# A change to a kernel

A Trainium2 kernel in raw Bass. Each change is traced through the code before it is run; then its result is given, and at the end why.

## The inputs

From the reference program:

~~~python
D_MODEL = 1024
BATCH = 1
SEQ = 2048
DEPTH = 1
D_MIX = D_MODEL
ATTN_WIDTH = D_MIX // 2
SSM_WIDTH = D_MIX - ATTN_WIDTH
QK_NOPE_DIM = 128
QK_ROPE_DIM = 64
V_HEAD_DIM = 128
N_ATTN_HEADS = ATTN_WIDTH // V_HEAD_DIM
Q_RANK = D_MODEL // 4
KV_RANK = D_MODEL // 8
ROPE_THETA = 10000.0
Q_BLOCK = 128
SSM_GROUP_CH = 16
SSM_GROUPS = SSM_WIDTH // SSM_GROUP_CH
SSM_STATE = 64
DT_MIN = 1e-3
DT_MAX = 1e-1
EPS = 1e-6
SPLITS = (Q_RANK, KV_RANK, QK_ROPE_DIM, ATTN_WIDTH, SSM_WIDTH, SSM_WIDTH)
D_IN = sum(SPLITS)
CTX_LEN = 256
GRID_W = 64
HEAD_DIM = 64
ATTN_HEADS = 8
ATTN_KV_HEADS = 2
GQA_GROUP = ATTN_HEADS // ATTN_KV_HEADS
RET_HEADS = 4
RET_QK_DIM = 64
RET_V_DIM = 128
ATTN_WIDTH_2 = ATTN_HEADS * HEAD_DIM
RET_WIDTH = RET_HEADS * RET_V_DIM
MIX_WIDTH = ATTN_WIDTH_2 + RET_WIDTH
PROJ_SIZES = (ATTN_WIDTH_2, ATTN_KV_HEADS * HEAD_DIM, ATTN_KV_HEADS * HEAD_DIM,
              RET_HEADS * RET_QK_DIM, RET_HEADS * RET_QK_DIM, RET_WIDTH, RET_WIDTH)
N_GROUPS = 4
def setup_inputs(seed=0):
    out = dict(first_inputs(seed))
    for name, value in second_inputs(seed + 1).items():
        if name != "x":
            out[name + "_2"] = value
    return out
def setup_inputs(seed=0):
    import zlib
    import numpy as np
    out = dict(_drawn_inputs(seed))
    spreads = {}
    factors = {'s5_lam_re': 64.0,
     'b_glu': 8.0,
     'ctx_2': 4.735,
     'c_ctx_2': 4.066,
     'b_ada_2': 6.044,
     'norm1_g_2': 5.173,
     'attn_q_norm_2': 8.0,
     'attn_k_norm_2': 8.0,
     'ret_gn_g_2': 8.0,
     'ret_gn_b_2': 8.0,
     'norm2_g_2': 4.031,
     'moe_b_grp_2': 8.0,
     'moe_b_exp_2': 27.973}
    for name, (base, spread) in spreads.items():
        noise = np.random.default_rng([zlib.crc32(name.encode()), seed]).standard_normal(out[name].shape)
        drawn = base * np.exp(spread * noise) if base else spread * noise
        out[name] = jnp.asarray(drawn.astype(out[name].dtype))
    for name, factor in factors.items():
        out[name] = (out[name] * factor).astype(out[name].dtype)
    return out
~~~

## The kernel

This version passes the check below. Parts that the changes do not touch are left out, as marked.

~~~python
import math
from contextlib import ExitStack
import numpy as np
import concourse.bass as bass
from concourse import mybir
F32 = mybir.dt.float32
I32 = mybir.dt.int32
F32R = mybir.dt.float32r
ALU = mybir.AluOpType
ACT = mybir.ActivationFunctionType
AX_X = mybir.AxisListType.X
ds = bass.ds
P = 128
BANK = 512
# ... lines 15 to 113 left out
def project_u(nc, I, D, C, E):
# ... lines 115 to 122 left out
    with ExitStack() as ctx:
# ... lines 124 to 148 left out
        pT = [k.ps(f"pT{b}") for b in range(2)]
        pU = [k.ps(f"pU{b}") for b in range(2)]
        pG = [k.ps(f"pG{b}") for b in range(2)]
# ... lines 152 to 154 left out
        S = {n: k.sem(n) for n in names}
# ... lines 156 to 162 left out
        def _(sp):
# ... lines 164 to 188 left out
            sp.dma_start(C["ident"][:], I["ident"]).then_inc(C["loaded"], 16)
# ... lines 190 to 236 left out
        def _(pe):
            def transposed(t):
# ... lines 239 to 243 left out
                for c in range(KC):
                    tr = pe.transpose((pG if t == 1 else pT)[c // 4][:, (c % 4) * P:(c % 4 + 1) * P], X[t % 2][:, c * P:(c + 1) * P], C["ident"][:])
                    if c % 4 == 3:
                        tr.then_inc(S["hT_ps"], 1)
            def products(g, piece, bank, done):
                for m in range(2):
                    out, cols = bank[:, m * GW:(m + 1) * GW], slice(m * P, (m + 1) * P)
# ... lines 251 to 263 left out
            for g in range(NGR):
                pe.wait_ge(S["h_high"], GT * (g + 1))
                for piece in range(PIECES):
                    if g == 0 and piece == 0:
                        pe.wait_ge(S["w_high_dve"], 1)
                    elif g == 0:
                        pe.wait_ge(S["w_high"], piece)
                    else:
                        pe.wait_ge(S["u_copied" if piece < 2 else "gs_copied"], 2 * (g - 1) + piece % 2 + 1)
# ... lines 273 to 278 stand in the diff
                b = t % 2
                act.wait_ge(x_loaded[b], 16 * (t // 2 + 1))
                act.activation(square[:], X[b][:], ACT.Square, accum_out=ssq[b][:]).then_inc(S["ssq_done"], 1)
                act.wait_ge(S["ssq_done"], t + 1)
                act.activation(std[b][:], ssq[b][:], ACT.Sqrt, bias=C["eps"][:], scale=1 / DM).then_inc(S["std_ready"], 1)
            def gained(t):
                g, half = t // GT, t % GT
                if t >= 2:
                    act.wait_ge(S["h_low"], t)
                hf, turned = (HF1, pG) if t == 1 else (HF[:], pT)
# ... lines 289 to 301 left out
            def gates_copied(g, n):
# ... lines 303 to 305 left out
                act.activation(GS[g % 2][:, 2 * n:2 * n + 2, :].rearrange("p m t -> p (m t)"), pG[n][:], ACT.Copy).then_inc(S["gs_copied"], 1)
# ... lines 307 to 517 left out
def project_z(nc, I, D, C, E):
    with ExitStack() as ctx:
# ... lines 520 to 549 left out
        pA, pB, pE, pF, pV, pK, pQ, pR = (k.ps(f"p{n}") for n in "ABEFVKQR")
# ... lines 551 to 554 left out
        S = {n: k.sem(n) for n in names}
# ... lines 556 to 648 left out
        def _(pe):
            def latent(i):
# ... lines 651 to 655 left out
                for c in range(KC):
                    pe.matmul(pA[:, 0:ZC], high_of(i, c), ZH[:, c, :], start=c == 0, stop=False)
                for c in range(KC):
                    pe.matmul(pA[:, 0:ZC], high_of(i, c), ZL[:, c, :], start=False, stop=False)
                if i % GT == 0 and g < OWN:
                    pe.wait_ge(hl_loaded[g % 2], 16 * ((OWN + 1 - g) // 2))
                for c in range(KC):
                    mm = pe.matmul(pA[:, 0:ZC], low_of(i, c), ZH[:, c, :], start=False, stop=c == KC - 1)
# ... lines 664 to 678 left out
            def latent_turned(i):
# ... lines 680 to 682 left out
                for c in range(3):
                    tr = pe.transpose(pE[:, c * P:(c + 1) * P], Z[i % 2][:, c * P:(c + 1) * P], C["ident"][:])
# ... lines 685 to 711 left out
            def rope_turned(i):
# ... lines 713 to 717 left out
                for c in range(2):
                    tr = pe.transpose(pR[:, c * P:(c + 1) * P], QRO[i % 2][:, 2 * c:2 * c + 2, :].rearrange("p h d -> p (h d)"), C["ident"][:])
                tr.then_inc(S["qrT_ps"], 1)
                pe.transpose(pR[:, 2 * P:3 * P], KRO[i % 2][:].rearrange("p a d -> p (a d)"), C["ident"][:]).then_inc(S["krT_ps"], 1)
# ... lines 722 to 728 left out
                    gate(i - 1)
                if i:
                    heads(i - 1)
                if i == 1:
                    gate(0)
            latent_turned(NT - 1)
            rope_turned(NT - 2)
# ... lines 736 to 741 stand in the diff
                b = i % 2
                act.wait_ge(S["z_ready"], i + 1)
                act.activation(square[:, 0:QR], Z[b][:, 0:QR], ACT.Square, accum_out=zss[b][:, 0:1])
                act.activation(square[:, QR:QR + KVR], Z[b][:, QR:QR + KVR], ACT.Square, accum_out=zss[b][:, 1:2]).then_inc(S["zss_done"], 1)
                act.wait_ge(S["zss_done"], i + 1)
                act.activation(zstd[b][:, 0:1], zss[b][:, 0:1], ACT.Sqrt, bias=C["eps"][:], scale=1 / QR)
                act.activation(zstd[b][:, 1:2], zss[b][:, 1:2], ACT.Sqrt, bias=C["eps"][:], scale=1 / KVR).then_inc(S["zstd_ready"], 1)
            def latent_copied(i):
                act.wait_ge(S["mmA"], i + 1)
                act.activation(Z[i % 2][:], pA[:, 0:ZC], ACT.Copy).then_inc(S["z_ready"], 1)
# ... lines 752 to 756 left out
            def rope_copies(i):
# ... lines 758 to 761 left out
                act.activation(QRT[b][:].rearrange("p h t -> p (h t)"), pR[:, 0:2 * P], ACT.Copy).then_inc(S["qrT_copied"], 1)
                act.activation(KRT[b][:], pR[:, 2 * P:3 * P], ACT.Copy).then_inc(S["krT_copied"], 1)
# ... lines 764 to 769 left out
            def heads_copied(i):
# ... lines 771 to 773 left out
                for bank, dst, made, done in ((pF, QN[b], "qn_ps", "qn_copied"), (pV, VB[b], "v_ps", "v_copied"), (pK, KN[b], "kn_ps", "kn_copied")):
                    act.wait_ge(S[made], i + 1)
                    out = dst[:] if dst is VB[b] else dst[:].rearrange("p h t -> p (h t)")
                    act.activation(out, bank[:], ACT.Copy).then_inc(S[done], 1)
# ... lines 778 to 813 left out
        def _(dve):
# ... lines 815 to 902 left out
            for i in range(2, NT):
                first, last = steps_before(i), steps_before(i + 1)
                latent_rope(i)
                for n in range(first, first + 3):
                    if n == 0:
                        dve.wait_ge(S["ga_low"], 2)
                    table_step(n // STEPS, n % STEPS)
                query_rope(i - 1)
                for n in range(first + 3, last):
# ... lines 912 to 917 stand in the diff
NROWS = 4
ROW = 256
def attention(nc, I, C, D, M, stage, copied, heads, dv, key_tiles, scale, nope, key_sets, sets_of_head, value_parts, parts_of_head, load_query,
              query_dmas, values, out):
    with ExitStack() as ctx:
        k = Kit(nc, ctx, stage, C["spent"])
        nk = key_tiles * P
# ... lines 925 to 937 left out
        pS = k.ps("pS", (P, banks, BANK))
        pT = [k.ps(f"pT{b}") for b in range(2)]
        pO = k.ps("pO")
# ... lines 941 to 961 left out
        S = {n: k.sem(n) for n in names}
# ... lines 963 to 1057 left out
        def _(pool):
# ... lines 1059 to 1102 left out
            def tile(t):
                low_queries(Tile(t.i + 1, 1 - t.b, t.n + t.b))
                pool.wait_ge(S["q_split"], t.i + 2)
                modulation(t)
                row(t)
            tiles(pool, NT - 1, tile, last=2)
            modulation(tile_at(NT - 1))
# ... lines 1110 to 1115 stand in the diff
                if g == 0 and h == 0:
                    pe.wait_ge(S["q_split"], t.i + 1)
                if g == 0 and t.first:
                    pe.wait_ge(S["k_split"], sets_of_head(h) - 1)
                    pe.wait_ge(S["k_split_dve"], sets_of_head(h))
                if not (t.first and h == 0):
                    pe.wait_ge(S["p_ready"], (u - 1) * banks + g + 1)
# ... lines 1123 to 1127 left out
                for n, (q, keys) in enumerate(products):
                    mm = pe.matmul(pS[:, g, 0:m * P], q[:, h, :], keys[:, g * BANK:g * BANK + m * P],
# ... lines 1130 to 1136 left out
            def turn(t, h, b, g):
# ... lines 1138 to 1141 left out
                for j in range(groups[g][1]):
                    x = PR[b][:, (4 * g + j) * P:(4 * g + j + 1) * P]
                    tr = pe.transpose(pT[g % 2][:, j * P:(j + 1) * P], x, C["ident"][:])
                tr.then_inc(S["t_ps"], 1)
            def apply(t, h, g):
# ... lines 1147 to 1153 left out
                for j in range(groups[g][1]):
                    jj = 4 * g + j
                    mm = pe.matmul(pO[:, 0:dv], PT[:, jj, :], values(V, h, jj), start=jj == 0, stop=jj == key_tiles - 1)
# ... lines 1157 to 1186 left out
                            of_unit_before(between[g], t, h)
                    if h == 1 and not t.first:
                        modulation(t.before())
                if not t.first:
                    row(t.before())
            tiles(pe, NT, tile)
            modulation(tile_at(NT - 1))
# ... lines 1194 to 1199 stand in the diff
                u = unit(t, h)
                for g in act_moves:
                    m = groups[g][1]
                    act.wait_ge(S["t_ps"], u * banks + g + 1)
                    act.activation(PT[:, 4 * g:4 * g + m, :].rearrange("p a b -> p (a b)"), pT[g % 2][:, 0:m * P], ACT.Copy).then_inc(S["act_moved"], 1)
            def exps(t, h, b):
                u = unit(t, h)
# ... lines 1207 to 1209 left out
                for g, m in groups:
                    act.activation(PR[b][:, g * BANK:g * BANK + m * P], pS[:, g, 0:m * P], ACT.Exp, bias=bias[b][:], scale=scale,
# ... lines 1212 to 1229 left out
        def _(dve):
            def maximum(t, h, b, g):
                u = unit(t, h)
                dve.wait_ge(S["s_ps"], u * banks + g + 1)
                dve.tensor_reduce(maxima[b][:, g:g + 1], pS[:, g, 0:groups[g][1] * P], AX_X, ALU.max).then_inc(S["maxima_ready"], 1)
# ... lines 1235 to 1240 left out
            def move(t, h, g):
# ... lines 1242 to 1244 left out
                dve.tensor_copy(PT[:, 4 * g:4 * g + m, :].rearrange("p a b -> p (a b)"), pT[g % 2][:, 0:m * P]).then_inc(S["dve_moved"], 1)
            def finish(t, h, b):
# ... lines 1247 to 1255 left out
                dve.tensor_scalar(OB[t.b][:, h * dv:(h + 1) * dv], pO[:, 0:dv], inverse[b][:], None, ALU.mult).then_inc(S["o_ready"], 1)
# ... lines 1257 to 1355 left out
def s5(nc, I, D, C, M):
    HD2 = 2 * HG
    with ExitStack() as ctx:
# ... lines 1359 to 1370 left out
        pW = [k.ps(f"pW{b}") for b in range(2)]
        pX = [k.ps(f"pX{b}") for b in range(4)]
        pY = [k.ps(f"pY{b}") for b in range(2)]
        names = """d_loaded zeroed w_ps w_moved L_ready s_ps turned summed scanned products_1 products_2 y_ps y_moved skip_ready k_ready""".split()
        S = {n: k.sem(n) for n in names}
# ... lines 1376 to 1456 left out
        def _(pe):
# ... lines 1458 to 1460 left out
            def prepare(h):
                b = h % RING
                pe.wait_ge(t_loaded[b], 32 * (h // RING + 1))
                for j in range(4):
                    n = USES * h + j
                    weights_free(n)
                    for g in range(HG):
                        w = eight((TV, TU)[j // 2][b], ("Bf", "Bb")[j % 2], g, 1 - j % 2)
                        w = pe.transpose(pW[n % 2][:, g * P:(g + 1) * P], w, C["ident"][:])
                    w.then_inc(S["w_ps"], 1)
                for j in range(2):
                    n = USES * h + 4 + j
                    weights_free(n)
                    for g in range(HG):
                        start_of_b = TV[b][:, TABLES.index(("Bf", "Bb")[j]), g, T8 * (1 - j), :]
                        w = pe.matmul(pW[n % 2][0:GC, g * P:(g + 1) * P], start_of_b, eight(TV[b], ("Cf", "Cb")[j], g, j), start=True, stop=True)
                    w.then_inc(S["w_ps"], 1)
            def states(h, j):
# ... lines 1479 to 1485 left out
                pe.matmul(pX[n % 4][:, 0:NCH], WB[b][:, j, :], x, start=True, stop=True)
                pe.matmul(pX[n % 4][:, NCH:2 * NCH], WB[b][:, HD2 + j, :], x, start=True, stop=True).then_inc(S["s_ps"], 1)
# ... lines 1488 to 1511 left out
            for h in range(TURNS):
# ... lines 1513 to 1520 left out
                    for g in range(HG):
                        within(h, g)
                        across(h, g)
                else:
                    for g in range(0, HG, 2):
                        within(h, g)
                    for g in range(HG):
# ... lines 1528 to 1533 stand in the diff
                b = h % 2
                for j in range(USES):
                    n = USES * h + j
                    act.wait_ge(S["w_ps"], n + 1)
                    if j == 0 and h >= 2:
                        act.wait_ge(S["s_ps"], HD2 * (h - 1))
                    if j == 4 and h >= 2:
                        act.wait_ge(L_dma[b], 32 * T8 * (h // 2))
                    if j < 4:
                        out, src = WB[b][:, HG * j:HG * j + HG, :], pW[n % 2][:]
                    else:
                        out, src = KS[b][:, HG * (j - 4):HG * (j - 3), :], pW[n % 2][0:GC, :]
# ... lines 1546 to 1566 left out
        def _(dve):
            def scan(h):
# ... lines 1569 to 1572 left out
                for j in range(HD2):
                    n = HD2 * h + j
                    dve.wait_ge(S["s_ps"], n + 1)
                    dve.tensor_tensor(R1[:, j, :], pX[n % 4][:, 0:NCH], COS[b][:, j, :], ALU.mult)
                    dve.tensor_tensor(R2[:, j, :], pX[n % 4][:, NCH:2 * NCH], SIN[b][:, j, :], ALU.mult).then_inc(S["turned"], 1)
# ... lines 1578 to 1594 left out
            dve.tensor_tensor(skip[:], bcast(C["ident"][0:GC, 0:GC].unsqueeze(1), shape), bcast(d_col[0:GC, :].unsqueeze(2), shape), ALU.mult).then_inc(S["skip_ready"], 1)
# ... lines 1596 to 1602 left out
def mix_1(nc, I, D, C, M):
    with ExitStack() as ctx:
# ... lines 1605 to 1625 left out
        pG, pN, pTr = k.ps("pG"), k.ps("pN"), k.ps("pTr")
# ... lines 1627 to 1630 left out
        S = {n: k.sem(n) for n in names}
# ... lines 1632 to 1794 left out
        def _(act):
# ... lines 1796 to 1803 left out
            def tile(t):
# ... lines 1805 to 1814 left out
                for m in range(SM):
                    s = act.activation(th2[:, m, :], pG[:, m * P:(m + 1) * P], ACT.Tanh, bias=half_b[:, m:m + 1], scale=0.5)
# ... lines 1817 to 1842 left out
            load_states(act, 0, range(SM // 2, SM))
            act.wait_ge(early["small_loaded"], 32)
            act.wait_ge(early["out_loaded"], 16)
            weights_high(range(SM))
            gelu_tanh(tile_at(0))
            for i in range(NT):
                tile(tile_at(i))
# ... lines 1850 to 1855 stand in the diff
                    return WH[:, c, :]
                def product(x, w, chunks, first=False, last=False):
                    for h in range(2):
                        for c in chunks:
                            mm = pe.matmul(pM[:, h, :], x[b][:, c, :], w(c)[:, h * BANK:(h + 1) * BANK],
                                           start=first and c == chunks[0], stop=last and c == chunks[-1])
                    return mm
# ... lines 1863 to 1877 left out
            def tile(t):
# ... lines 1879 to 1882 left out
                for m in range(SM):
                    for c in range(SM):
                        mm = pe.matmul(pG[:, m * P:(m + 1) * P], w_glu[:, c, m * P:(m + 1) * P], v[:, c, :], start=c == 0, stop=c == SM - 1)
# ... lines 1886 to 1893 left out
                for c in range(SM):
                    tr = pe.transpose(pTr[:, c * P:(c + 1) * P], tha[:, c, :], C["ident"][:])
# ... lines 1896 to 1907 left out
def project_2(nc, I, D, C, M):
    with ExitStack() as ctx:
# ... lines 1910 to 1928 left out
        pT = [k.ps(f"pT{b}") for b in range(2)]
        pZ = [k.ps(f"pZ{b}") for b in range(5)]
        pR = k.ps("pR")
        names = """weights_loaded turn ssq_done std_ready rstd_ready h_ready hT_ps hT_ready z_ps zq_moved zk_moved zr_moved v_moved g_tanh g_moved
            hss_done hsd_ready hr_ready zn_ready roped tr_ps tr_moved sq_ready rope_1 kr_moved w_high w_split hT_full hT_low v_stored t_stored""".split()
        S = {n: k.sem(n) for n in names}
# ... lines 1935 to 1956 left out
        def banks_of(t):
            return {1: (512, 768), 2: BANKS2[2], 3: BANKS2[3]} if is_ctx(t) else dict(enumerate(BANKS2))
        def made(t, n):
            return 5 * NT + 3 * (t.i - NT) + n if is_ctx(t) else 5 * t.i + n + 1
        def turns_before(i):
            return 3 * i - 2 * of_context(i)
        def v_stores_before(i):
# ... lines 1964 to 1969 stand in the diff
        @block.sync
        def _(sp):
            wait = waiting_sp(sp, S["turn"])
            sp.sem_inc(S["v_stored"], 16 * V_STORES)
            sp.sem_inc(S["t_stored"], 16 * T_STORES)
            def load_x(i, b, ctx_tile=False):
                src = I["ctx"][(i - NT) * P:(i - NT + 1) * P, :] if ctx_tile else D["x1"][ds(i * P, P), :]
# ... lines 1977 to 2008 left out
                if not t.first:
                    store(t.before())
            tiles(sp, NT, tile, last=3)
            for i in range(NT, NTT):
                tile(tile_at(i))
            store(tile_at(NTT - 1))
            sp.wait_ge(S["v_stored"], v_stores_before(NTT))
# ... lines 2016 to 2021 stand in the diff
                pe.wait_ge(S["tr_moved"], turns_before(i) + 1)
                for n in (1,) if is_ctx(t) else range(3):
                    cols = ((0, 4), (4, 5), (5, 9))[n]
                    bank = (pR, pT[0], pT[1])[n]
                    for m in range(*cols):
                        at = (m - cols[0]) * P
                        tr = pe.transpose(bank[:, at:at + P], ZR[:, 2 * m:2 * m + 2, :].rearrange("p h d -> p (h d)"), C["ident"][:])
                    tr.then_inc(S["tr_ps"], 1)
            def transposed(t):
# ... lines 2031 to 2034 left out
                for c in range(KC):
                    tr = pe.transpose(pT[c // 4][:, (c % 4) * P:(c % 4 + 1) * P], X[b][:, c * P:(c + 1) * P], C["ident"][:])
# ... lines 2037 to 2054 left out
                    for c in range(KC):
                        mm = pe.matmul(pZ[n][:, 0:hi - lo], HL[b][:, c, :], WH[:, c, lo:hi], start=False, stop=c == KC - 1)
                    mm.then_inc(S["z_ps"], 1)
                    if n == 3 and not is_last(t):
                        transposed(after(t))
                    if n == 2 and not t.first:
                        turned(t.before())
# ... lines 2062 to 2067 stand in the diff
                i, b = t.i, t.b
                act.wait_ge(x_loaded[b], 16 * t.n + 16)
                if not t.first:
                    act.wait_ge(S["hT_low"], i)
                act.activation(HF[:].rearrange("p a b -> p (a b)"), X[b][:], ACT.Square, accum_out=ssq[b][:]).then_inc(S["ssq_done"], 1)
                act.wait_ge(S["ssq_done"], i + 1)
                act.activation(std[b][:], ssq[b][:], ACT.Sqrt, bias=C["eps"][:], scale=1 / DM).then_inc(S["std_ready"], 1)
            def modulate(t):
                i, b = t.i, t.b
                who = 1 if is_ctx(t) else 0
                for half in range(2):
                    act.wait_ge(S["hT_ps"], 2 * i + half + 1)
                    for c in range(4 * half, 4 * half + 4):
                        a = act.activation(HF[:, c, :], pT[half][:, (c % 4) * P:(c % 4 + 1) * P], ACT.Identity,
# ... lines 2082 to 2106 left out
            def moves(t):
                for at, n in enumerate((1,) if is_ctx(t) else range(3)):
# ... lines 2109 to 2113 left out
                    act.activation(dst.rearrange("p a b -> p (a b)"), (pR, pT[0], pT[1])[n][:, 0:width], ACT.Copy).then_inc(S["tr_moved"], 1)
# ... lines 2115 to 2220 left out
def attention_2(nc, I, C, D, M):
# ... lines 2222 to 2234 left out
    with ExitStack() as ctx:
# ... lines 2236 to 2254 left out
        pA = [k.ps(f"pA{b}", (P, 2, BANK)) for b in range(2)]
        pB = [k.ps(f"pB{b}") for b in range(2)]
        pO = [k.ps(f"pO{b}") for b in range(2)]
# ... lines 2258 to 2260 left out
        S = {n: k.sem(n) for n in names}
# ... lines 2262 to 2296 left out
        def _(pool):
# ... lines 2298 to 2308 left out
                pool.wait_ge(S["k_high"], g + 1)
                pool.tensor_tensor(KL[g][HD:P, :], KX[g][HD:P, :], KH[g][HD:P, :].bitcast(F32), ALU.subtract).then_inc(S["k_split"], 1)
            pool.wait_ge(S["k_split"], HKV)
            k.clear_spent(pool)
            for t in range(STEPS):
                if t % KT2 not in BY_VECTOR:
                    pool.wait_ge(S["p_high"], t + 1)
# ... lines 2316 to 2321 stand in the diff
                    if r == NG2:
                        pe.wait_ge(S["row_ready"], u + 1)
                    else:
                        pe.wait_ge(S["maxed"], u * NG2 + r + 1)
            def scores_for_max(u, r):
                i, g = divmod(u, HKV)
                h, lo, hi = GROUPS[r]
# ... lines 2329 to 2334 left out
                for at in range(lo, hi, BANK):
                    n = min(BANK, hi - at)
                    mm = pe.matmul(pA[c % 2][:, (at - lo) // BANK, 0:n], QA1[i % 2][:, g * G4 + h, :], KH[g][:, at:at + n], start=True, stop=True)
                mm.then_inc(S["max_ps"], 1)
            def max_to_row(u):
# ... lines 2340 to 2342 left out
                for h in range(G4):
                    tr = pe.transpose(pA[c % 2][0:1, 0, h * P:(h + 1) * P], top[u % 2][:, h:h + 1], C["ident"][:])
# ... lines 2345 to 2358 left out
            def apply(t):
# ... lines 2360 to 2368 left out
                pe.matmul(pO[u % 2][:], VH[:, j, g, :], high, start=first, stop=False)
                pe.matmul(pO[u % 2][:], VL[:, j, g, :], high, start=False, stop=False)
# ... lines 2371 to 2374 left out
                pe.matmul(pO[u % 2][:], VH[:, j, g, :], low, start=False, stop=last).then_inc(S["o_ps"], 1)
# ... lines 2376 to 2378 left out
            for t in range(STEPS):
                u, j = divmod(t, KT2)
                scores(t)
                if u + 1 < UNITS:
                    if j < NG2:
                        scores_for_max(u + 1, j)
                    elif j == NG2 + 2:
                        max_to_row(u + 1)
                if t >= LAG:
# ... lines 2388 to 2393 stand in the diff
                c = u * TURNS + NG2
                i, g = divmod(u, HKV)
                act.wait_ge(S["row_ps"], u + 1)
                if u < 2 * HKV:
                    act.wait_ge(S["q_zeros"], 2)
                else:
                    act.wait_ge(S["s_ps"], (u - 2 * HKV + 1) * KT2)
                act.activation(QA2[i % 2][0:1, g * G4:(g + 1) * G4, :].rearrange("p h t -> p (h t)"), pA[c % 2][0:1, 0, :], ACT.Copy).then_inc(S["row_ready"], 1)
# ... lines 2402 to 2442 left out
        def _(dve):
# ... lines 2444 to 2462 left out
            def maximum(u, r):
# ... lines 2464 to 2466 left out
                src = pA[c % 2][:].rearrange("p a b -> p (a b)")[:, 0:hi - lo]
# ... lines 2468 to 2479 left out
            def finish(u):
                i, g = divmod(u, HKV)
                o = pO[u % 2]
# ... lines 2483 to 2526 left out
def retention(nc, I, D, C, M):
    with ExitStack() as ctx:
        k = Kit(nc, ctx, "r", C["spent"])
        NTT = NT + NC2
        GRP = NT // 4
# ... lines 2532 to 2546 left out
        pX = [k.ps(f"pX{b}") for b in range(2)]
        pO = [k.ps(f"pO{b}") for b in range(GRP)]
        names = """loaded_n k_zeros step kz_ready u_ps u_moved s_ps s_moved qx_ready states_run states_ready o_ps normed
            stats_ready std_ready out_ready quarter_stats quarter_std quarter_shift quarter_out k_loaded""".split()
        S = {n: k.sem(n) for n in names}
# ... lines 2552 to 2626 left out
        def _(act):
# ... lines 2628 to 2638 left out
            def states_moved(h):
# ... lines 2640 to 2642 left out
                act.activation(SR[:, 0, :], pX[turn_u(h, 0) % 2][:, 0:RV], ACT.Copy).then_inc(S["u_moved"], 1)
                for j in range(GRP):
                    act.wait_ge(S["u_ps"], (1 + GRP) * h + j + 2)
                    src = pX[turn_u(h, j + 1) % 2][:].rearrange("p (a b) -> p a b", a=4)
# ... lines 2647 to 2653 left out
            def normalised(h):
# ... lines 2655 to 2659 left out
                for n in range(NT):
                    a = act.activation(O[h % 2][:, n, :], pO[n // 4][:, n % 4 * RV:(n % 4 + 1) * RV], ACT.Identity,
# ... lines 2662 to 2668 left out
            def quarter_normalised(q):
# ... lines 2670 to 2673 left out
                for n in range(4 * q, 4 * q + 4):
                    a = act.activation(O[h % 2][:, n, :], pO[n // 4][:, n % 4 * RV:(n % 4 + 1) * RV], ACT.Identity,
# ... lines 2676 to 2691 left out
        def _(dve):
# ... lines 2693 to 2702 left out
            def decayed(h):
                for j in range(GRP):
                    dve.wait_ge(S["s_ps"], GRP * h + j + 1)
                    dve.tensor_tensor(ST[:, 4 * j:4 * j + 4, :], pX[turn_s(h, j) % 2][:].rearrange("p (a b) -> p a b", a=4),
                                      bcast(DT[:, h:h + 1, :], [P, 4, P]), ALU.mult).then_inc(S["s_moved"], 1)
            def statistics(h):
                for n in range(NT):
                    if n % 4 == 0:
                        dve.wait_ge(S["o_ps"], GRP * h + n // 4 + 1)
                    last = dve.bn_stats(stats[:, n, :], pO[n // 4][:, n % 4 * RV:(n % 4 + 1) * RV])
# ... lines 2713 to 2728 left out
            def quarter_statistics(q):
                dve.wait_ge(S["o_ps"], GRP * (HR - 1) + q + 1)
                for n in range(4 * q, 4 * q + 4):
                    last = dve.bn_stats(stats[:, n, :], pO[n // 4][:, n % 4 * RV:(n % 4 + 1) * RV])
# ... lines 2733 to 2758 left out
                quarter_statistics(q)
                if q:
                    quarter_shifts(q - 1)
                if q >= 2:
                    quarter_gated(q - 2)
            quarter_shifts(GRP - 1)
            quarter_gated(GRP - 2)
# ... lines 2766 to 2771 stand in the diff
                    if r < 1 + GRP:
                        pe.wait_ge(S["u_moved"], (1 + GRP) * h + r + 1)
                    else:
                        pe.wait_ge(S["s_moved"], GRP * h + r - GRP)
            def products(h):
                v = V[h % 2]
                pe.wait_ge(S["kz_ready"], h + 1)
                values_known(pe, h)
                free(turn_u(h, 0))
                for c in range(NC2):
                    mm = pe.matmul(pX[turn_u(h, 0) % 2][:, 0:RV], KZ[:, NT + c, :], v[:, NT + c, :], start=c == 0, stop=c == NC2 - 1)
                mm.then_inc(S["u_ps"], 1)
                for j in range(GRP):
                    free(turn_u(h, j + 1))
                    for n in range(4 * j, 4 * j + 4):
                        mm = pe.matmul(pX[turn_u(h, j + 1) % 2][:, n % 4 * RV:(n % 4 + 1) * RV], KZ[:, n, :], v[:, n, :], start=True, stop=True)
                    mm.then_inc(S["u_ps"], 1)
            def scores(h, j):
                free(turn_s(h, j))
                for n in range(4 * j, 4 * j + 4):
                    tok = slice(n * P, (n + 1) * P)
                    mm = pe.matmul(pX[turn_s(h, j) % 2][:, n % 4 * P:(n % 4 + 1) * P], K_[:, tok], Q[h % 2][:, tok], start=True, stop=True)
                mm.then_inc(S["s_ps"], 1)
            def outputs(h):
# ... lines 2796 to 2798 left out
                for j in range(GRP):
# ... lines 2800 to 2802 left out
                    for n in range(4 * j, 4 * j + 4):
                        o = pO[j][:, n % 4 * RV:(n % 4 + 1) * RV]
# ... lines 2805 to 2827 left out
def mix_2(nc, I, D, C, M):
    with ExitStack() as ctx:
# ... lines 2830 to 2844 left out
        pT = k.ps("pT")
        pH = [k.ps(f"pH{b}") for b in range(2)]
        pM, pL = [k.ps(f"pM{b}", (P, 2, BANK)) for b in range(2)], k.ps("pL")
        names = """weights_loaded turn ct_ps ct_ready m_ps gated x2_ready ssq_done std_ready rstd_ready xh_ready h_ps h_ready l_ps l_moved a_high a_split ct_split scaled shift_moved""".split()
        S = {n: k.sem(n) for n in names}
        loaded, a_loaded, x_loaded, stored = ([k.sem(f"{n}{b}") for b in range(2)] for n in ("loaded", "a_loaded", "x_loaded", "stored"))
        block = ctx.enter_context(nc.Block())
        def is_last(t):
# ... lines 2853 to 2858 stand in the diff
        @block.sync
        def _(sp):
            wait = waiting_sp(sp, S["turn"])
            for b in range(2):
                sp.sem_inc(stored[b], 32)
            def load(t):
                b = t.b
# ... lines 2866 to 2893 left out
                    if not (isinstance(t.i, int) and t.i == NT - 1):
                        load_x(Tile(t.i + 1, 1 - t.b, t.n + t.b))
                if not (isinstance(t.i, int) and t.i >= NT - 2):
                    wait(S["a_split"], t.i + 1)
                    load_attention(Tile(t.i + 2, t.b, t.n + 1))
            tiles(sp, NT, tile, last=3)
            store(tile_at(NT - 1))
            for b in range(2):
# ... lines 2902 to 2907 stand in the diff
                    pe.wait_ge(S["h_ready"], 2 * t.i)
                for c in range(KC):
                    tr = pe.transpose(pH[c // 4][:, (c % 4) * P:(c % 4 + 1) * P], XH[t.b][:, c * P:(c + 1) * P], C["ident"][:])
                    if c % 4 == 3:
                        tr.then_inc(S["h_ps"], 1)
            def logits(t):
                pe.wait_ge(S["h_ready"], 2 * t.i + 2)
# ... lines 2915 to 2918 left out
                for c in range(KC):
                    mm = pe.matmul(pL[:, 0:NL], HT[:, c, :], w_r[:, c, :], start=c == 0, stop=c == KC - 1)
                mm.then_inc(S["l_ps"], 1)
            def branches_transposed(t):
# ... lines 2923 to 2926 left out
                for c in range(RW // P):
                    tr = pe.transpose(pT[:, c * P:(c + 1) * P], RT[b][:, c * P:(c + 1) * P], C["ident"][:])
# ... lines 2929 to 2958 left out
        def _(act):
# ... lines 2960 to 2965 left out
            def branches_moved(t):
# ... lines 2967 to 2972 left out
                act.activation(CH[b][:, QA // P:KC, :].rearrange("p a b -> p (a b)"), pT[:], ACT.Copy).then_inc(S["ct_ready"], 1)
# ... lines 2974 to 2990 left out
        def _(dve):
            def branches_split(t):
# ... lines 2993 to 2997 left out
                dve.tensor_tensor(low, pT[:], high.bitcast(F32), ALU.subtract).then_inc(S["ct_split"], 1)
# ... lines 2999 to 3022 left out
            def logits(t):
                dve.wait_ge(S["l_ps"], t.i + 1)
                dve.tensor_tensor(M["logits"][:, ds(t.i, 1), :], pL[:, 0:NL].unsqueeze(1), b_r[:].unsqueeze(1), ALU.add).then_inc(S["l_moved"], 1)
# ... lines 3026 to 3033 left out
def dispatch(nc, I, D, C, M):
    with ExitStack() as ctx:
# ... lines 3036 to 3056 left out
        pw, pt, ps, pb = k.ps("pw"), k.ps("pt"), k.ps("ps"), k.ps("pb")
        names = """loaded exp1_in exp1 exp2_in exp2 step chosen ranks first_known tokens_in rows_in listed cleared
            matrices experts_in experts_ps slots_ready""".split()
        S = {n: k.sem(n) for n in names}
# ... lines 3061 to 3079 left out
        def _(act):
            act.wait_ge(M["constants_loaded"], 16 * len(DISPATCH_CONSTANTS))
            act.activation(ones_r[:], C["ones"][:], ACT.Copy)
            act.activation(not_below[:], upper[:], ACT.Copy, bias=-1.0).then_inc(S["matrices"], 1)
            act.wait_ge(S["exp1_in"], 1)
            act.activation(g1[0][:], g1[0][:], ACT.Exp).then_inc(S["exp1"], 1)
            act.wait_ge(S["exp2_in"], 1)
# ... lines 3087 to 3092 stand in the diff
            pe.matmul(pt[:], ones_r[:], m, start=True, stop=True)
            pe.matmul(pw[:], not_below[:], m, start=True, stop=True).then_inc(S["ranks"], 1)
            pe.wait_ge(S["experts_in"], 1)
            pe.transpose(pb[0:1, 0:P], expert_of[:], C["ident"][:]).then_inc(S["experts_ps"], 1)
            pe.wait_ge(S["tokens_in"], 1)
            for q in range(4):
                pe.wait_ge(S["rows_in"], q + 1)
# ... lines 3100 to 3105 stand in the diff
            tt = lambda out, a, b, op: do(dve.tensor_tensor(out, a, b, op))
            dve.wait_ge(M["constants_loaded"], 16 * len(DISPATCH_CONSTANTS))
            def first_of(out, values, top, rev, scratch, n):
                shape = [P, NT, n]
                tt(scratch, values, bcast(top.unsqueeze(2), shape), ALU.is_equal)
                tt(scratch, scratch, bcast(rev[:].unsqueeze(1), shape), ALU.mult)
                do(dve.tensor_reduce(s1["w"][:], scratch, AX_X, ALU.max))
# ... lines 3113 to 3159 left out
            do(dve.tensor_copy(blk[0:1, :], pb[0:1, 0:NBT]))
            dve.tensor_copy(M["block_expert"][0:1, :], blk[0:1, :]).then_inc(S["first_known"], 1)
            tt(place[:], pw[:].rearrange("p (t e) -> p t e", e=NE), upto[:].rearrange("p e t -> p t e"), ALU.add)
# ... lines 3163 to 3194 left out
def experts(nc, I, D, C, M, block):
    with ExitStack() as ctx:
# ... lines 3197 to 3207 left out
        pT = k.ps("pT", (P, 2, BANK))
        pG, pU, pH = k.ps("pG"), k.ps("pU"), k.ps("pH")
        pD = k.ps("pD", (P, 2, BANK))
        names = "turn t_ps xt_high xt_low g_ps u_ps th_ready silu_ready hh_ready ht_ps ht_high ht_low d_ps y_ready".split()
        S = {n: k.sem(n) for n in names}
# ... lines 3213 to 3270 left out
        def _(pe):
            def transposed(t):
                pe.wait_ge(x_loaded[t.b], 16 * t.n + 16)
                for c in range(KC):
                    tr = pe.transpose(pT[:, c // 4, (c % 4) * P:(c % 4 + 1) * P], XG[t.b][:, c * P:(c + 1) * P], C["ident"][:])
                tr.then_inc(S["t_ps"], 1)
            def gate_up(t, bank, n, x, w, first=False, last=False):
                for c in range(KC):
                    mm = pe.matmul(bank[:], x[t.b][:, c, :], w[n][:, c * DE:(c + 1) * DE], start=first and c == 0, stop=last and c == KC - 1)
                return mm
            def hidden_transposed(t):
                pe.wait_ge(S["hh_ready"], t.i + 1)
                for c in range(KD):
                    tr = pe.transpose(pH[:, c * P:(c + 1) * P], HH[:, c, :], C["ident"][:])
# ... lines 3285 to 3301 left out
            def tile(t):
# ... lines 3303 to 3307 left out
                gate_up(t, pG, "gate", XH, WH, first=True)
# ... lines 3309 to 3312 left out
                gate_up(t, pG, "gate", XL, WH)
                pe.wait_ge(w_low["gate"], i + 1)
                gate_up(t, pG, "gate", XH, WL, last=True).then_inc(S["g_ps"], 1)
# ... lines 3316 to 3328 left out
        def _(act):
# ... lines 3330 to 3332 left out
            def move(t):
                act.wait_ge(S["t_ps"], t.i + 1)
                act.activation(XH[t.b][:].rearrange("p a b -> p (a b)"), pT[:].rearrange("p a b -> p (a b)"), ACT.Copy).then_inc(S["xt_high"], 1)
# ... lines 3336 to 3345 left out
            def tile(t):
# ... lines 3347 to 3355 left out
                act.activation(TH[:], pG[:], ACT.Tanh, scale=0.5).then_inc(S["th_ready"], 1)
# ... lines 3357 to 3368 left out
        def _(dve):
# ... lines 3370 to 3373 left out
            def move(t):
                dve.wait_ge(S["xt_high"], t.i + 1)
                flat = lambda x: x[:].rearrange("p a b -> p (a b)")
                dve.tensor_tensor(flat(XL[t.b]), flat(pT), flat(XH[t.b]).bitcast(F32), ALU.subtract).then_inc(S["xt_low"], 1)
# ... lines 3378 to 3381 left out
            def tile(t):
# ... lines 3383 to 3387 left out
                dve.scalar_tensor_tensor(HH[:], by_chunk(TH), 1.0, by_chunk(pG), ALU.add, ALU.mult).then_inc(S["silu_ready"], 1)
# ... lines 3389 to 3398 left out
def combine(nc, I, D, C, M, out, block):
    with ExitStack() as ctx:
# ... lines 3401 to 3407 left out
        pS = [k.ps(f"pS{n}", (P, 2, BANK)) for n in range(3)]
        ssq, std, rstd = (k.sb(n, [P, NT]) for n in ("ssq", "std", "rstd"))
        names = "loaded_c diagonal_ready sum_ready gated x3_ready ssq_done std_ready rstd_ready out_ready".split()
        S = {n: k.sem(n) for n in names}
# ... lines 3412 to 3444 left out
        def _(act):
# ... lines 3446 to 3450 left out
            for i in range(NT):
                for n in range(2):
                    d = act.activation(diagonal[n][:, i, :], C["ident"][:], ACT.Copy, scale=M["weights"][:, n, i:i + 1])
# ... lines 3454 to 3457 left out
        def _(pe):
            for i in range(NT):
                b = i % DEEP
                pe.wait_ge(S["diagonal_ready"], i + 1)
                if i >= len(pS):
                    pe.wait_ge(S["gated"], i - len(pS) + 1)
                pe.wait_ge(y2_loaded[b], 16 * (i // DEEP + 1))
                for h in range(2):
                    cols = slice(h * BANK, (h + 1) * BANK)
                    pe.matmul(pS[i % len(pS)][:, h, :], diagonal[1][:, i, :], Y2[b][:, cols], start=True, stop=False)
                pe.wait_ge(y1_loaded[b], 16 * (i // DEEP + 1))
                for h in range(2):
                    cols = slice(h * BANK, (h + 1) * BANK)
                    mm = pe.matmul(pS[i % len(pS)][:, h, :], diagonal[0][:, i, :], Y1[b][:, cols], start=False, stop=True)
                mm.then_inc(S["sum_ready"], 1)
        @block.vector
        def _(dve):
# ... lines 3475 to 3481 left out
            for i in range(NT):
                b = i % DEEP
                dve.wait_ge(S["sum_ready"], i + 1)
                dve.tensor_tensor(Y1[b][:], pS[i % len(pS)][:].rearrange("p a b -> p (a b)"), gate[:], ALU.mult).then_inc(S["gated"], 1)
# ... lines 3486 to 3491 left out
def block_pair_kernel(nc, I, out):
# ... lines 3493 to 3502 left out
    with ExitStack() as ctx:
        spent = []
        k = Kit(nc, ctx, "all", spent)
        C = {"spent": spent, "ident": k.sb("ident", [P, P]), "ones": k.sb("ones", [P, P]), "eps": k.sb("eps", [P, 1]),
# ... lines 3507 to 3579 left out
def laid_out(inp):
# ... lines 3581 to 3586 left out
    I = {n: c(inp[n][0]) for n in ("x", "w_in", "w_uq", "w_ukv", "w_glu", "w_out")}
# ... lines 3588 to 3624 left out
        I[n] = c(inp[n + "_2"][0])
    I["final_g"] = all_partitions(inp["final_norm_g_2"])
    I["ident"] = np.eye(P, dtype=f)
# ... lines 3628 to 3650 left out
    I = {n: nc.dram_tensor("in_" + n, a.shape, mybir.dt.from_np(a.dtype), kind="ExternalInput").ap() for n, a in arrays.items()}
# ... lines 3652 to 3655 left out
~~~

## The check

Each version is built for the chip and then run in the instruction-level simulator with its race detector on. The run must end, and the outputs must be finite and agree with the reference within bounds. A version can fail by a data race, a semaphore race, a deadlock, NaN or inf, wrong values, a read of memory that it has not written, or a refusal by the build. The simulator fills memory that was never written with NaN and refuses most reads of bytes that still belong to an earlier tile.

## Change 1, to the kernel above

~~~diff
--- before.py
+++ after.py
@@ -273,6 +273,7 @@
                     products(g, piece, (pU if piece < 2 else pG)[piece % 2], S["mm_u" if piece < 2 else "mm_g"])
                     if piece < GT and g + 1 < NGR:
                         transposed(GT * (g + 1) + piece)
+            keep_busy(pe, pT[0], C["ident"], 38)
         @block.scalar
         def _(act):
             def square_sum(t):
@@ -736,6 +737,7 @@
             heads(NT - 1)
             gate(NT - 1)
             rope_turned(NT - 1)
+            keep_busy(pe, pA, C["ident"], 20)
         @block.scalar
         def _(act):
             def latent_stats(i):
@@ -912,6 +914,9 @@
                     table_step(n // STEPS, n % STEPS)
             query_rope(NT - 1)
 HIGH_BITS = -4096
+def keep_busy(pe, bank, ident, n):
+    for _ in range(n):
+        pe.matmul(bank[:, 0:P], ident[:], ident[:], start=True, stop=True)
 def high_part(dve, out, x):
     return dve.tensor_scalar(out.bitcast(I32), x.bitcast(I32), HIGH_BITS, None, ALU.bitwise_and)
 NMOD = 6
@@ -1110,6 +1115,7 @@
             row(tile_at(NT - 1))
         @block.tensor
         def _(pe):
+            keep_busy(pe, pO, C["ident"], 56)
             def scores(t, h, g):
                 u = unit(t, h)
                 m = groups[g][1]
@@ -1194,6 +1200,7 @@
             for steps in between:
                 of_unit_before(steps, tile_at(NT), 0)
             row(tile_at(NT - 1))
+            keep_busy(pe, pS[:, 0, :], C["ident"], 24)
         @block.scalar
         def _(act):
             def move(t, h):
@@ -1528,6 +1535,7 @@
                         if g % 2:
                             within(h, g)
                         across(h, g)
+            keep_busy(pe, pW[0], C["ident"], 16)
         @block.scalar
         def _(act):
             def move_weights(h):
@@ -1850,6 +1858,7 @@
             last_stage_sqrt(tile_at(NT - 1))
         @block.tensor
         def _(pe):
+            keep_busy(pe, pG, C["ident"], 50)
             def last_stage(t):
                 i, b = t.i, t.b
                 def high_part(c):
@@ -1964,6 +1973,7 @@
             return 16 * (V_STORES * (i + 1) - of_context(i))
         def t_stores_before(i):
             return 16 * (T_STORES * (i + 1) - 2 * of_context(i))
+            keep_busy(pe, pG, C["ident"], 30)
         @block.gpsimd
         def _(pool):
             k.clear_spent(pool)
@@ -2016,6 +2026,7 @@
             sp.wait_ge(S["t_stored"], t_stores_before(NTT))
         @block.tensor
         def _(pe):
+            keep_busy(pe, pR, C["ident"], 8)
             def turned(t):
                 i = t.i
                 pe.wait_ge(S["roped"], i + 1)
@@ -2062,6 +2073,7 @@
             transposed(tile_at(0))
             tiles2(pe, tile)
             turned(tile_at(NTT - 1))
+            keep_busy(pe, pT[0], C["ident"], 8)
         @block.scalar
         def _(act):
             def square_sum(t):
@@ -2316,6 +2328,7 @@
                     pool.tensor_tensor(PL[:, t % RING, :], PT[:, t % RING, :], PH[:, t % RING, :].bitcast(F32), ALU.subtract).then_inc(S["p_low"], 1)
         @block.tensor
         def _(pe):
+            keep_busy(pe, pO[0], C["ident"], 54)
             def free(c):
                 if c >= 2:
                     u, r = divmod(c - 2, TURNS)
@@ -2388,6 +2401,7 @@
                     apply(t - LAG)
             for t in range(STEPS - LAG, STEPS):
                 apply(t)
+            keep_busy(pe, pA[0][:, 0, :], C["ident"], 30)
         @block.scalar
         def _(act):
             def row(u):
@@ -2766,6 +2780,7 @@
             quarter_gated(GRP - 1)
         @block.tensor
         def _(pe):
+            keep_busy(pe, pX[0], C["ident"], 22)
             def free(c):
                 if c >= 2:
                     h, r = divmod(c - 2, TURNS)
@@ -2853,6 +2868,7 @@
             return isinstance(t.i, int) and t.i == NT - 1
         def after(t):
             return Tile(t.i + 1, 1 - t.b, t.n + t.b)
+            keep_busy(pe, pX[0], C["ident"], 56)
         @block.gpsimd
         def _(pool):
             k.clear_spent(pool)
@@ -2902,6 +2918,7 @@
                 sp.wait_ge(stored[b], 32 + 32 * (NT // 2))
         @block.tensor
         def _(pe):
+            keep_busy(pe, pL, C["ident"], 10)
             def transposed(t):
                 pe.wait_ge(S["xh_ready"], t.i + 1)
                 if not t.first:
@@ -3087,6 +3104,7 @@
             act.activation(s1["r"][:], s1["r"][:], ACT.Exp).then_inc(S["exp2"], 1)
         @block.tensor
         def _(pe):
+            keep_busy(pe, pb, C["ident"], 42)
             pe.wait_ge(S["matrices"], 1)
             pe.wait_ge(S["chosen"], 1)
             m = MM[:].rearrange("p t e -> p (t e)")
@@ -3100,6 +3118,7 @@
                 for j in range(8 * q, 8 * q + 8):
                     mm = pe.matmul(ps[:, 0:NB + 1], in_row[:, j, :], in_block[:, j, :], start=j == 0, stop=j == 2 * NT - 1)
             mm.then_inc(S["listed"], 1)
+            keep_busy(pe, pw, C["ident"], 32)
         @block.vector
         def _(dve):
             do = in_turn(dve, S["step"])
~~~

### Trace

1. Hunks in order; `keep_busy` issues n matmuls into columns 0 to 127 of a bank, with `C["ident"]` as both operands, and has no wait and no increment.
 - `project_u`, end of PE: `pT[0]`, 38 matmuls.
 - `project_z`, end of PE: `pA`, 20.
 - Helper `keep_busy` defined beside `HIGH_BITS`.
 - `attention`, start: `pO`, 56; end: `pS[:, 0, :]`, 24.
 - `s5`, end: `pW[0]`, 16.
 - `mix_1`, start: `pG`, 50.
 - `project_2`: a line after the `return` of `t_stores_before`; start of PE: `pR`, 8; end: `pT[0]`, 8.
 - `attention_2`, start: `pO[0]`, 54; end: `pA[0][:, 0, :]`, 30.
 - `retention`, start: `pX[0]`, 22.
 - `mix_2`: a line after the `return` of `after`; start: `pL`, 10.
 - `dispatch`, start: `pb`, 42; end: `pw`, 32.

2. Legality of the new instruction. `ident` is `[P, P]` in SBUF, so each matmul has K = 128, M = 128, N = 128 and fills 512 bytes per partition of one 2 KiB bank. The views `pS[:, 0, :]` and `pA[0][:, 0, :]` are `(P, BANK)`, and `bank[:, 0:P]` slices them correctly. Output goes to PSUM only. `start=True, stop=True` opens and closes a group by itself. Is the helper defined in time? It is a module-level function called when a stage is built, so its position after `project_z` is harmless. Legal.

3. The two lines after a `return`. In `t_stores_before` the line before is `return 16 * (T_STORES * (i + 1) - 2 * of_context(i))`; in `after` it is `return Tile(t.i + 1, 1 - t.b, t.n + t.b)`. The names `pe` and `pG`, or `pe` and `pX`, do not exist there. Does that raise a name error? Python resolves them only on execution, and the lines are unreachable. They emit nothing.

4. The start calls. In `attention`, `pO` is next written by PE with `start=jj == 0`, so the dummy product is replaced and its bits cleared. `mix_1` uses `start=c == 0` on `pG`; `retention` begins `pX` with `start=c == 0`; `mix_2` uses `start=c == 0` on `pL`; `project_2` transposes into `pR`; `attention_2` starts `pO` with `start=first`; `dispatch` transposes into `pb`. The Trainium skill's PSUM page says that MATMULs start and complete in program order, so writes land in issue order on this one engine. Who could still be reading those bytes? Only an earlier stage that had the same banks; the stages' ends are left out, so this is not settled by the printed lines. `ident` was loaded by `sp.dma_start(C["ident"][:], I["ident"])` in `project_u` and used by PE transposes there. No fault is shown at the starts.

5. `project_u` end. `pT[0]` is read by `gained`, through `turned`, for tiles other than t = 1. The last group's products begin with `pe.wait_ge(S["h_high"], GT * (g + 1))`, which counts all tiles' high parts. Those are made from the `HF` that ACT took out of `pT`; the maker of `h_high` is left out, but the count covers the last tile. PE issues no later transposes in the last group, since `g + 1 < NGR` is false. Nothing printed shows a reader left over.

6. `project_z` end. `pA` is read by `act.activation(Z[i % 2][:], pA[:, 0:ZC], ACT.Copy).then_inc(S["z_ready"], 1)`. PE then runs `latent_turned(NT - 1)`, which transposes `Z` for that last tile, and so needs that copy finished. Its wait is left out, but it has to follow the copy. Then come `rope_turned(NT - 2)`, `heads(NT - 1)`, `gate(NT - 1)` and `rope_turned(NT - 1)`. No reader of `pA` is left.

7. `attention` end. Bank 0 of `pS` is last read by `maximum` and then by `exps`, which makes `PR`. `turn` transposes `PR` and `apply` follows before the final `row`. The exponentials of the last unit are upstream of those transposes, so bank 0 is free.

8. `s5` end. Bank `pW[0]` last holds n = `USES * h + 4`, as n is even there. `within` consumes `LL`, which is built from the moved tables in `KS`, filled from `pW`. Its wait is left out. No fault is shown.

9. `attention_2` end. `pA[0]` is last read by `maximum(UNITS - 1, NG2 - 1)`, and `pA[1]` by `row(UNITS - 1)`, which increments `row_ready`; `free` waits for `pe.wait_ge(S["row_ready"], u + 1)` on that turn, and later scores use `QA2`. The last `LAG` applies come after all the scores of the last unit. No fault is shown.

10. `dispatch` end. `pw` is read by DVE in `tt(place[:], pw[:]...`. PE reaches the call after four waits on `rows_in`, which lie behind `tokens_in`; token placement depends on `place`. The lines between are left out, so this is only plausible.

11. `project_2` end, traced with care. The queue ends:
`turned(tile_at(NTT - 1))`
`keep_busy(pe, pT[0], C["ident"], 8)`.
Tile `NTT - 1` is one of the context tiles `range(NT, NTT)`, so `is_ctx(t)` holds and `turned` runs only n = 1. There `cols` is `(4, 5)` and `bank = (pR, pT[0], pT[1])[n]` is `pT[0]`. One transpose, m = 4, `at` = 0, writes `pT[0][:, 0:128]`, and `tr.then_inc(S["tr_ps"], 1)` follows. That is the last line of `turned`; its only waits, `roped` and `tr_moved`, come before the transpose.

12. Who reads that block? ACT in `moves`: `act.activation(dst..., (pR, pT[0], pT[1])[n][:, 0:width], ACT.Copy).then_inc(S["tr_moved"], 1)`, with n = 1 for a context tile, so from `pT[0]`. Is there a PE wait for this `tr_moved` before the new matmuls? `pe.wait_ge(S["tr_moved"], turns_before(i) + 1)` covers the moves of earlier tiles, since it precedes the transpose whose result is moved. `keep_busy` has no wait. So the first new matmul writes columns 0 to 127 of `pT[0]` directly behind the transpose, while ACT has just been released by `tr_ps`.

13. Could order on PE or ACT close it? PE order places the matmul after the transpose only; ACT's read runs on another engine and nothing returns to PE. The bytes are identical: same bank, all 128 partitions, the same 128 columns. The PSUM page of the Trainium skill also warns that a TensorE write against a ScalarE read in one bank and quadrant is a collision. The turned keys of the last context tile could also be replaced by identity values.

14. Ranking. The dead lines and the start calls produce no shown fault. The unordered pair at the end of `project_2`, the `pT[0]` matmul against ACT's copy of the last context tile, exists on every schedule. No added semaphore operation can hang, and no operand is refused. The race detector is expected to report the write to `pT[0]` against ACT's read before any output is compared.

Verdict before the run: it fails with a data race (chance of passing: 4 in 100).

### Result

The version failed with a data race.

~~~text
PsumBankConflict: PSUM bank conflict (core 0): Activation READ(p2_pT0) and the earlier PE WRITE(p2_pT0) both use PSUM bank 0, partitions 0-31, and nothing orders them: the earlier instruction is PE instruction #10302 and engine Activation is only synchronized with PE instructions through #10294.
Prior Instruction I-12527 :  PE Matmult out=[dt.float32@p2_pT0_set:[[512, 128], [1, 128]]] in=[dt.float32@all_ident_set:[[128, 128], [1, 128]], dt.float32@all_ident_set:[[128, 128], [1, 128]]] start_tensor_calc=True stop_tensor_calc=True tile_size=(128, 128) tile_position=(0, 0) 
Current Instruction I-12795 : ACT Activation wait:S[p2_t_stored]>=1120 out=[dt.float32@p2_TA_set+512:[[640, 128], [1, 128]]] in=[dt.float32@p2_pT0_set:[[512, 128], [1, 128]], 0, 1, 0] func=ActivationFunctionType.Copy  update:S[p2_tr_moved]++1
~~~

## Trying a fix

Steps 11 to 13 found this fault. ACT `I-12795` copies `p2_pT0` into `p2_TA_set+512` for the last context tile, ordered only through PE #10294, while `keep_busy` in `project_2` has already written bank 0 as late as PE #10302. The closing matmuls need a bank without a pending reader.

~~~diff
--- before.py
+++ after.py
@@ -2074,5 +2074,5 @@
             tiles2(pe, tile)
             turned(tile_at(NTT - 1))
-            keep_busy(pe, pT[0], C["ident"], 8)
+            keep_busy(pe, pR, C["ident"], 8)
         @block.scalar
         def _(act):
~~~

A context tile turns only through `pT[0]`. `pR` was last filled for tile NT - 1, and `turned(tile_at(NTT - 1))` waits on `tr_moved` for the moves of all earlier tiles, so ACT has finished with `pR`. No count or allocation changes. The remaining risk is a hidden conflict in a later stage, chiefly the closing calls on `pA[0]` in `attention_2` and `pw` in `dispatch`, whose left-out waits likely order them. Chance of passing: 88 in 100.

The patched version passed the check.

The run confirms that the eight closing matmuls pass in `pR`; the version was not run on a chip. The patch cures the fault: the writes leave the bank that ACT still reads, with no wait added and nothing of the change given up. That `turns_before(i) + 1` covers all earlier moves likely rests on an extra `tr_moved` increment in left-out lines.

## Why change 1 failed

In each 32-partition quadrant that PE writes, another engine's access to the same PSUM bank must be ordered before or after the write, and a read that needs the old data must come before it; PE order gives neither. The rule comes from the message, and the PSUM page of the Trainium skill agrees. Before the change, the transpose of the last context tile was the last PE write of the stage to `pT[0]`, so ACT's copy needed no answer to PE. On a chip the copy could take wrong or identity values, depending on timing (not run).

The trace in hindsight. The forecast was right. Steps 11 to 13 decided it. Step 9 is wrong in one detail: `free(c)` tests turn `c - 2`, and no turn two after the last unit's row is issued, so `free` never waits for the `row_ready` of `row(UNITS - 1)`; on PE that order can come from the scores that use `QA2`, whose waits are left out. The patched version keeps every call and moves one to another bank. It passes, so in the simulator the doubts of steps 4 to 10 are settled, and step 3's unreachable lines do no harm. Steps 4 to 10 rested partly on left-out lines; step 10 was called only plausible. The trace named no second fault, and none showed.

To carry over. When dummy matmuls are appended to a PE queue, find the last accesses by the other engines to the chosen PSUM bank, in the quadrants written, and require that they are ordered before the matmuls, by a PE wait or through a chain of waits; otherwise add the wait, or choose a bank for which the order already holds; PE order after the transpose does not cover ACT's copy of it.
